# A change to a kernel

A Trainium2 kernel in raw Bass for eight cores. Each change is traced through the code before it is run; then its result is given, and at the end why.

## The inputs

From the reference program:

~~~python
D_MODEL = 1024
BATCH = 1
SEQ = 128
DEPTH = 1
DEC_BATCH = 1
DEC_SEQ = 1024
PAST_LEN = 128
GRID_W = 64
N_ATT_HEADS = 8
ATT_HEAD_DIM = 64
ATT_WIDTH = N_ATT_HEADS * ATT_HEAD_DIM
WIN_ROWS = 8
WIN_COLS = 16
N_ML_HEADS = 4
ML_HEAD_DIM = 128
ML_WIDTH = N_ML_HEADS * ML_HEAD_DIM
MIX_WIDTH = ATT_WIDTH + ML_WIDTH
N_GATES = 4 * N_ML_HEADS
PROJ_WIDTH = 3 * ATT_WIDTH + 4 * ML_WIDTH + N_GATES
ML_CHUNK = 64
D_FF = 2816
CONV_WIDTH = 3
ROPE_THETA = 10000.0
Q_BLOCK = 128
EPS = 1e-6
kernel_name = 'hybrid_natten_mlstm_prefix_dit_step'
_drawn_inputs = setup_inputs
def setup_inputs(seed: int = 0) -> dict:
    key = jax.random.key(seed)
    ks = jax.random.split(key, 26)
    f32 = jnp.float32
    def nrm(k, shape, s=1.0):
        return jax.random.normal(k, shape, f32) * s
    L = DEPTH
    i_bias = nrm(ks[0], (L, 2, 1, N_ML_HEADS), 0.1)
    f_bias = jnp.linspace(3.0, 6.0, N_ML_HEADS, dtype=f32) + nrm(ks[1], (L, 2, 1, N_ML_HEADS), 0.1)
    b_gate = jnp.concatenate([i_bias, f_bias], axis=2).reshape(L, N_GATES)
    return {
        'x_prompt': nrm(ks[2], (BATCH, SEQ, D_MODEL)),
        'x_sample': nrm(ks[3], (DEC_BATCH, DEC_SEQ, D_MODEL)),
        'cache_k': nrm(ks[4], (DEC_BATCH, L, PAST_LEN, N_ATT_HEADS, ATT_HEAD_DIM)),
        'cache_v': nrm(ks[5], (DEC_BATCH, L, PAST_LEN, N_ATT_HEADS, ATT_HEAD_DIM)),
        'state_C': nrm(ks[6], (DEC_BATCH, L, 2, N_ML_HEADS, ML_HEAD_DIM, ML_HEAD_DIM), 0.1),
        'state_n': nrm(ks[7], (DEC_BATCH, L, 2, N_ML_HEADS, ML_HEAD_DIM), 0.1),
        'state_m': nrm(ks[8], (DEC_BATCH, L, 2, N_ML_HEADS), 0.5),
        'c': nrm(ks[9], (DEC_BATCH, D_MODEL)),
        'c_ctx': nrm(ks[10], (D_MODEL,)),
        'w_mod': nrm(ks[11], (L, D_MODEL, 6 * D_MODEL), 0.5 * D_MODEL ** -0.5),
        'b_mod': nrm(ks[12], (L, 6 * D_MODEL), 0.02),
        'norm1_g': 1.0 + nrm(ks[13], (L, D_MODEL), 0.02),
        'norm2_g': 1.0 + nrm(ks[14], (L, D_MODEL), 0.02),
        'w_in': nrm(ks[15], (L, D_MODEL, PROJ_WIDTH), D_MODEL ** -0.5),
        'b_gate': b_gate,
        'q_norm_g': 1.0 + nrm(ks[16], (L, ATT_HEAD_DIM), 0.02),
        'k_norm_g': 1.0 + nrm(ks[17], (L, ATT_HEAD_DIM), 0.02),
        'rpb': nrm(ks[18], (L, N_ATT_HEADS, 2 * WIN_ROWS - 1, 2 * WIN_COLS - 1), 0.1),
        'ml_norm_g': 1.0 + nrm(ks[19], (L, ML_WIDTH), 0.02),
        'w_out': nrm(ks[20], (L, MIX_WIDTH, D_MODEL), MIX_WIDTH ** -0.5),
        'w_up': nrm(ks[21], (L, D_MODEL, 2 * D_FF), D_MODEL ** -0.5),
        'conv_w': nrm(ks[22], (L, CONV_WIDTH, 2 * D_FF), CONV_WIDTH ** -0.5),
        'conv_b': nrm(ks[23], (L, 2 * D_FF), 0.02),
        'w_down': nrm(ks[24], (L, D_FF, D_MODEL), D_FF ** -0.5),
    }
def setup_inputs(seed=0):
    import zlib
    import numpy as np
    out = dict(_drawn_inputs(seed))
    spreads = {}
    factors = {'cache_k': 4.542,
     'cache_v': 3.4,
     'state_C': 8.0,
     'state_n': 8.0,
     'state_m': 8.0,
     'norm2_g': 8.0,
     'q_norm_g': 8.0,
     'k_norm_g': 8.203,
     'rpb': 49.611,
     'ml_norm_g': 25.117,
     'conv_b': 8.0}
    for name, (base, spread) in spreads.items():
        noise = np.random.default_rng([zlib.crc32(name.encode()), seed]).standard_normal(out[name].shape)
        drawn = base * np.exp(spread * noise) if base else spread * noise
        out[name] = __import__('jax').numpy.asarray(drawn.astype(out[name].dtype))
    for name, factor in factors.items():
        out[name] = (out[name] * factor).astype(out[name].dtype)
    return out
~~~

## The kernel

This version passes the check below. Parts that the changes do not touch are left out, as marked.

~~~python
from contextlib import ExitStack
import concourse.bass as bass
from concourse import mybir
F32 = mybir.dt.float32
F32R = mybir.dt.float32r
ALU = mybir.AluOpType
ACT = mybir.ActivationFunctionType
AX = mybir.AxisListType
CORES = 8
P = 128
D = 1024
KT = D // P
# ... lines 13 to 17 left out
AH, AD = 8, 64
# ... lines 19 to 27 left out
BLK = 512
# ... lines 29 to 31 left out
OWN = STEP + 2
NEAR = 5 * P
TOK = 8 * P
TT = TOK // P
NT = NEAR // P
FAR = TOK - NEAR
CTX_AT = OWN - CTX
QT = OWN // 2
KEYS = NEAR + P
AT = KEYS // P
# ... lines 42 to 54 stand in the diff
    def mod(*blocks):
        out.extend(("m", b, k) for k in range(KT) for b in blocks)
    def weights(n):
        out.extend(("w", at[0] + i) for i in range(n))
# ... lines 59 to 75 stand in the diff
    return out
STREAM = stream_order()
PLACE = {e: n for n, e in enumerate(STREAM)}
SPLITS = sum(1 for e in STREAM if e[0] == "w")
IN_AT = [GATE_N + IN_N * n for n in range(7)]
OUT_AT = GATE_N + 7 * IN_N
# ... lines 82 to 106 stand in the diff
def mod_turn(b):
    return (MOD_ON_TENSOR if b in MOD_ON_TENSOR else MOD_ON_VECTOR).index(b)
# ... lines 109 to 112 left out
class Links:
    def __init__(self, eng, sem):
        self.eng, self.sem, self.k = eng, sem, 0
    def wait(self, ins):
        ins.then_inc(self.sem, 1)
        self.k += 1
        self.eng.wait_ge(self.sem, self.k)
class Weights:
    def __init__(self, nc, ctx, io):
# ... lines 122 to 128 stand in the diff
        self.late_hi, self.late_lo = sem("late_hi"), sem("late_lo")
        self.released = sem("released")
        self.more = ExitStack()
        self.loaded = 0
    def early(self, nc, ctx):
        self.hi = ctx.enter_context(nc.sbuf_tensor("high_slices", [P, S, BLK], F32R))
        self.lo = ctx.enter_context(nc.sbuf_tensor("low_slices", [P, S, BLK], F32R))
# ... lines 136 to 138 left out
    def grow(self, nc, ctx):
        self.raw_more = ctx.enter_context(nc.sbuf_tensor("more_raw_slices", [P, R_END - R, BLK], F32))
# ... lines 141 to 147 stand in the diff
        (hi, lo), at = (self.late_parts[0], at) if at < S_MIX else (self.late_parts[1], at - S_MIX)
        return hi[:, at:at + 2, :], lo[:, at:at + 2, :]
    def parts(self, i, cols=slice(0, BLK)):
        if i < OUT_AT:
            return self.hi[:, i % S, cols], self.lo[:, i % S, cols]
        hi, lo = self.late_pair(late_turn(i))
        return hi[:, i % 2, cols], lo[:, i % 2, cols]
    def load(self, sp, until):
        while 2 * self.loaded < min(until, len(STREAM)):
            q = self.loaded
            before = PAIR_BEFORE[q]
            for e in [] if before is None else STREAM[2 * before:2 * before + 2]:
                if e[0] == "w" and whole(e[1]):
                    sp.wait_ge(self.released, e[1] + 1)
                elif e[0] == "w":
                    self.wait_low(sp, e[1])
                elif e[1] in MOD_ON_TENSOR:
                    sp.wait_ge(self.mod_taken, mod_turn(e[1]) * KT + e[2] + 1)
                else:
                    sp.wait_ge(self.mod_used, mod_turn(e[1]) * KT + e[2] + 1)
            sp.dma_start(self.raw_at(2 * q, 2), self.io["stream"][:, 2 * q:2 * q + 2, :]).then_inc(self.raw_in[PAIR_SLOT[q]], 16)
            self.loaded += 1
# ... lines 170 to 179 left out
    def act(self, act, slices):
        for i in slices:
            raw = self.wait_raw(act, ("w", i))
            if i >= S:
                act.wait_ge(self.released, i - S + 1)
            act.activation(self.parts(i)[0], raw, ACT.Copy).then_inc(self.hi_act, 1)
    def low(self, eng, i):
        eng.wait_ge(self.hi_act, i + 1)
        hi, lo = self.parts(i)
        return eng.tensor_tensor(lo, self.raw_at(PLACE["w", i]), hi.bitcast(F32), ALU.subtract)
    def dve(self, dve, slices):
        for i in slices:
            if not early_on_pool(i):
                self.low(dve, i).then_inc(self.lo_dve, 1)
    def pool(self, pool, slices):
        for i in slices:
            if early_on_pool(i):
                self.low(pool, i).then_inc(self.lo_pool, 1)
# ... lines 198 to 215 left out
    mm = pe.matmul(out, a[0], b, start=first, stop=last)
# ... lines 217 to 221 left out
def block_of(k):
    return range(IN_AT[k], IN_AT[k] + IN_N)
COLS = {}
for _name, _n in (("c", KT), ("b_mod", 6 * KT), ("gains", 2 * KT), ("b_gate", 1), ("qk_gain", 2), ("ml_gain", MH), ("m_init", 1),
                  ("flag", 1), ("edge", 1), ("conv_w", 3 * 2 * FT), ("conv_b", 2 * FT)):
    COLS[_name] = slice(sum(s.stop - s.start for s in COLS.values()), sum(s.stop - s.start for s in COLS.values()) + _n)
# ... lines 228 to 232 left out
def project(nc, io, keep, w, right):
    with ExitStack() as ctx, ExitStack() as far:
        def sb(name, shape, dt=F32):
            return ctx.enter_context(nc.sbuf_tensor(name, shape, dt))
        def ps(name, n):
            return ctx.enter_context(nc.psum_tensor(name, [P, n], F32))
        def sem(name):
            return ctx.enter_context(nc.semaphore(name))
        cols, mats, modc = keep["cols"], keep["mats"], keep["mod"]
        w.early(nc, ctx)
        space = right.enter_context(nc.sbuf_tensor("tokens", [P, TT * (MW + MH * HD)], F32, side="right"))
        xT = space[:, 0:KT * TOK].rearrange("p (k n) -> p k n", k=KT)
        keep["k_ml"] = k_ml = space[:, 0:TT * MW].rearrange("p (t n) -> p t n", t=TT)
        keep["v_ml"] = v_ml = space[:, TT * MW:].rearrange("p (t h n) -> p t h n", t=TT, h=MH)
        h_far = far.enter_context(nc.sbuf_tensor("pj_h_far", [P, KT, 2, FAR], F32R, side="right"))
# ... lines 248 to 258 stand in the diff
        ak_norm = [scratch[:, 4 * HP * OWN + j * AW:4 * HP * OWN + (j + 1) * AW] for j in range(2)]
        ak_sq = scratch[:, 4 * HP * OWN + 2 * AW:4 * HP * OWN + 3 * AW]
        lf, li, run, row_tmp = (scratch[0:RW, j * TOK:(j + 1) * TOK] for j in range(4))
        gain = sb("pj_gain", [P, KT])
        csilu = keep["csilu"]
        acc = [sb(f"pj_mod_acc{j}", [P, BLK]) for j in range(2)]
# ... lines 265 to 271 stand in the diff
        res = sb("pj_own_result", [RW, 3, OWN])
        nat = sb("pj_own_rows", [RW, 3, 2 * P])
        tiny = sb("pj_tiny", [RW, 8])
        two = ps("pj_two", 2 * BLK)
        rows = ps("pj_rows", 2 * BLK)
        unit = [ps(f"pj_unit{j}", BLK) for j in range(3)]
# ... lines 278 to 289 stand in the diff
        scaled = sem("pj_scaled")
        h_hi = sem("pj_h_hi")
        far_shifted = sem("pj_far_shifted")
        h_lo_near = sem("pj_h_lo_near")
        h_lo_far = sem("pj_h_lo_far")
# ... lines 295 to 303 left out
        kv_done = sem("pj_kv_done")
# ... lines 305 to 327 left out
        KV_BANKS = 5
        ones, ident = keep["ones"], mats[:, MATS["ident"]]
        def near_or_far(k, t):
            if t < NT:
                return [h_near[:, k, part, t * P:(t + 1) * P] for part in range(2)]
# ... lines 333 to 351 stand in the diff
            for t in range(NT):
                pool.wait_ge(ak_summed, t + 1)
                link.wait(pool.tensor_scalar(ak_sum[:, t, :], ak_sum[:, t, :], 1.0 / AD, EPS, ALU.mult, ALU.add))
                pool.tensor_tensor(ak_sum[:, t, :], ak_sum[:, t, :], half[:, :], ALU.pow).then_inc(ak_rstd, 1)
            pool.wait_ge(context_in, 32)
        def wait_kv(eng, b, t):
            if t == TT - 1:
                eng.wait_ge(w.released, IN_AT[b] + KT)
            else:
# ... lines 361 to 369 stand in the diff
            a = [rows[:, 0:BLK], rows[:, BLK:], unit[0][:, :], spare[:, :]] if b == MO else [two[:, 0:BLK], two[:, BLK:], unit[1][:, :], unit[2][:, :]]
# ... lines 371 to 382 left out
        def _(pe):
            def mod_slices(b, ks):
                for k in ks:
                    raw = w.wait_raw(pe, ("m", b, k))
                    pe.matmul(mod_row_bank(b), csilu[:, k:k + 1], raw, start=(k == 0), stop=(k == KT - 1)).then_inc(w.mod_taken, 1)
            def mod_columns(*blocks):
                if blocks[0]:
                    pe.wait_ge(mod_read, blocks[0])
                if blocks[-1] in MOD_ON_TENSOR:
                    pe.wait_ge(mod_row, mod_turn(blocks[-1]) + 1)
                for b in blocks:
                    if b not in MOD_ON_TENSOR:
                        pe.wait_ge(w.mod_used, (mod_turn(b) + 1) * KT)
# ... lines 396 to 410 stand in the diff
            mod_columns(0, 1)
            def gate_product(out, tokens, k, h, first, last):
# ... lines 413 to 429 stand in the diff
                        w.wait_low(pe, IN_AT[b] + k)
                    mm = three(pe, bank, near_or_far(k, t), w.parts(IN_AT[b] + k), k == 0, k == KT - 1)
                    if last:
                        mm.then_inc(w.released, 1)
                return mm
# ... lines 435 to 455 left out
            def ak_turn(t):
# ... lines 457 to 459 left out
                for hp in range(HP):
# ... lines 461 to 482 stand in the diff
                pe.wait_ge(own_rows, 1)
                for t in range(1, TT):
                    pe.transpose(rows[:, (t - 1) * RW:t * RW], run[:, t * P:(t + 1) * P], ident[0:RW, 0:RW])
                for t in range(2):
# ... lines 487 to 503 stand in the diff
            pe.wait_ge(own_sum, 8)
# ... lines 505 to 509 left out
            for t in range(NT):
# ... lines 511 to 514 left out
                if t == 0:
                    for at, bank in rms_cuts():
                        mm = pe.matmul(bank, mats[:, MATS["swap"]], keep["q_ml"][:, :, :].rearrange("p h n -> p (h n)")[:, at], start=True, stop=True)
# ... lines 518 to 525 stand in the diff
                wait_bank(NT + t)
                mm = token_tile(AV, t, token_bank(NT + t), t == NT - 1)
                if t < NT - 1:
# ... lines 529 to 534 stand in the diff
            act.dma_start(cols[:, :], io["cols"]).then_inc(cols_in, 16)
# ... lines 536 to 568 stand in the diff
                wait_kv(act, MV, t)
                act.wait_ge(ones_set, 2)
                act.activation(v_ml[:, t, :, 0:MD], kv_bank(n).rearrange("p (h n) -> p h n", h=MH), ACT.Copy).then_inc(kv_read, 1)
# ... lines 572 to 580 left out
            link.wait(act.activation(row_tmp, row_tmp, ACT.Exp, scale=-1.0))
# ... lines 582 to 600 stand in the diff
            take_k(TT - 1)
# ... lines 602 to 647 left out
        def _(dve):
            link = Links(dve, vec_link)
            dve.memset(keep["eps"][:, :], EPS)
            dve.memset(half[:, :], -0.5)
            dve.memset(ones[:, :], 1.0).then_inc(ones_set, 1)
            dve.memset(nat[:, :, :], 0.0)
            dve.memset(keep["qT"][AD:P, 0, :, :], 0.0)
            dve.memset(keep["qT"][0:AD, 1, :, :], 0.0)
            dve.wait_ge(silu_c, 1)
            def mod_block(b, ks=range(KT)):
                turn = mod_turn(b)
                to = acc[turn % 2][:, :]
                if turn >= 2 and ks[0] == 0:
                    dve.wait_ge(cols_done, MOD_ON_VECTOR[turn - 2] + 1)
                for k in ks:
                    raw = w.wait_raw(dve, ("m", b, k))
                    if k == 0:
                        dve.tensor_scalar(to, raw, csilu[:, 0:1], None, ALU.mult).then_inc(w.mod_used, 1)
                    else:
                        dve.wait_ge(w.mod_used, turn * KT + k)
                        dve.scalar_tensor_tensor(out=to, in0=raw, scalar=csilu[:, k:k + 1], in1=to, op0=ALU.mult, op1=ALU.add).then_inc(w.mod_used, 1)
            for j in range(KT // 2):
# ... lines 670 to 672 left out
                dve.tensor_tensor(sq_sum[j % 2], sq[0], sq[1], ALU.add).then_inc(added, 1)
            def mod_take(*blocks):
                dve.wait_ge(cols_done, blocks[-1] + 1)
# ... lines 676 to 736 stand in the diff
            dve.memset(run[:, 0:OWN], 0.0)
            link.wait(dve.tensor_reduce(tiny[:, 0:1], li[:, OWN:], AX.X, ALU.max))
            link.wait(dve.tensor_tensor(tiny[:, 2:3], tiny[:, 0:1], tiny[:, 1:2], ALU.max))
# ... lines 740 to 749 left out
            link.wait(dve.tensor_tensor(res[:, 2, :], res[:, 2, :], res[:, 1, :], ALU.add))
            dve.tensor_copy(nat[0:RB, :, 0:OWN], res[0:RB, :, :])
            dve.tensor_copy(nat[RB:RW, :, 0:OWN], res[RB:RW, :, ::-1]).then_inc(own_rows, 1)
            dve.wait_ge(own_exp, 5)
# ... lines 754 to 760 stand in the diff
                    dve.wait_ge(k_rope, t)
                x = k_raw[t % 2].rearrange("p (h g a f) -> p h g a f", h=MH, g=2, a=2)
                y = k_ml[:, t, :].rearrange("p (h g a f) -> p h g a f", h=MH, g=2, a=2)
                z = k_tmp.rearrange("p (h g a f) -> p h g a f", h=MH, g=2, a=2)
                c = cos[:, t:t + 1, :, :].to_broadcast([P, MH, 2, 32])
                s = sin[:, t:t + 1, :, :].to_broadcast([P, MH, 2, 32])
                for a in range(2):
                    dve.tensor_tensor(y[:, :, :, a, :], x[:, :, :, a, :], c, ALU.mult)
                    op = dve.tensor_tensor(z[:, :, :, a, :], x[:, :, :, 1 - a, :], s, ALU.mult)
                link.wait(op)
                for a in range(2):
                    op = dve.tensor_tensor(y[:, :, :, a, :], y[:, :, :, a, :], z[:, :, :, a, :], ALU.add if a else ALU.subtract)
                op.then_inc(k_rope, 1)
            rope(0)
            rope(1)
# ... lines 776 to 795 stand in the diff
                    dve.tensor_tensor(to(c), to(c), bank[:, OWN:2 * OWN], ALU.add).then_inc(own_sum, 1)
# ... lines 797 to 820 left out
            link.wait(dve.tensor_tensor(q[:, :, :], q[:, :, :], angles("cos_q", MH), ALU.mult))
            dve.tensor_tensor(flat, flat, q_tmp, ALU.add)
# ... lines 823 to 831 stand in the diff
            for b in range(2):
                at = slice(AD * b, AD * b + AD)
                dve.scalar_tensor_tensor(out=keep["qT"][at, b, :, :].rearrange("p h n -> p (h n)"), in0=q_raw[at], scalar=q_gain[at, 0:1],
# ... lines 835 to 844 stand in the diff
        def sb(name, shape, dt=F32):
            return ctx.enter_context(nc.sbuf_tensor(name, shape, dt))
        def sem(name):
            return ctx.enter_context(nc.semaphore(name))
        cols, mats, ones, pick = keep["cols"], keep["mats"], keep["ones"], keep["pick"]
        ident = mats[:, MATS["ident"]]
        k_ml, v_ml, q_ml, kT, v_at, qT, rows, w_cols = (keep[n] for n in ("k_ml", "v_ml", "q_ml", "kT", "v_at", "qT", "rows", "w_cols"))
# ... lines 852 to 866 left out
        bias = [sb(f"mx_bias{j}", [P, KEYS]) for j in range(3)]
        prob = [sb(f"mx_prob{j}", [P, KEYS]) for j in range(3)]
        probT = [kw[j][:, 0:AT, 0:QT] for j in range(2)]
        acc = keep["mod_acc"] = [keep[name][:, :, :].rearrange("p h n -> p (h n)")[:, 0:BLK] for name in ("q_ml", "o_gate")]
# ... lines 871 to 1066 left out
            def weights(n):
                act.wait_ge(dm_done, n + 1)
                act.activation(dm[n % 2][:, :, :], dm[n % 2][:, :, :], ACT.Exp).then_inc(w_done, 1)
# ... lines 1070 to 1219 left out
        def sb(name, shape, dt=F32):
            return ctx.enter_context(nc.sbuf_tensor(name, shape, dt))
        def sem(name):
            return ctx.enter_context(nc.semaphore(name))
        w.grow(nc, ctx)
        cols, modc, mixed = keep["cols"], keep["mod"], keep["mix"]
        xo = sb("fi_x", [P, KT, OWN])
        x1 = sb("fi_x1", [P, KT, OWN])
        sq = xn = y = sb("fi_y", [P, KT, OWN])
        rstd = sb("fi_rstd", [P, OWN])
        gain = sb("fi_gain", [P, KT])
# ... lines 1231 to 1241 left out
        x_in = sem("fi_x_in")
        x1_done = sem("fi_x1_done")
        squared = sem("fi_squared")
# ... lines 1245 to 1247 left out
        rstd_done = sem("fi_rstd_done")
# ... lines 1249 to 1432 left out
            dve.scalar_tensor_tensor(out=gain[:, :], in0=modc[:, SC2 * KT:(SC2 + 1) * KT], scalar=1.0, in1=cols[:, COLS["gains"]][:, KT:2 * KT],
                                     op0=ALU.add, op1=ALU.mult)
# ... lines 1435 to 1509 left out
    lo, hi = LAT, 0
# ... lines 1511 to 1514 left out
        lo, hi = min(lo, rs * GRID_W + cs), max(hi, (rs + WIN_ROWS - 1) * GRID_W + cs + WIN_COLS)
    lo, hi = min(lo, a), max(hi, e)
# ... lines 1517 to 1520 left out
    before, after = np.arange(a - 1, -1, -1), np.arange(e, LAT)
# ... lines 1522 to 1526 left out
    mask_i, mask_f = np.zeros((RW, TOK), f), np.zeros((RW, TOK), f)
    cos, sin = np.ones((TOK, 2, 32), f), np.zeros((TOK, 2, 32), f)
    at = np.arange(TOK)
    if core < LATENT_CORES:
        tokens = token_lists(core)
# ... lines 1532 to 1538 left out
        own = (at >= CTX_AT) & (at < OWN)
# ... lines 1540 to 1548 left out
    pairs = np.kron(np.eye(2, dtype=f), np.ones((AD, AD), f))
    mats = np.concatenate([eye, eye[partner], pairs, own_t(cos).reshape(P, OWN), (own_t(sin) * sign).reshape(P, OWN)], axis=1)
    pick = np.zeros((RW, 2 * MH, P), f)
# ... lines 1552 to 1555 left out
    return {"mask_i": mask_i, "mask_f": mask_f, "cos": tile(cos), "sin": tile(sin), "mats": mats, "pick": pick,
            "causal": causal.reshape(2, 2, P, OWN).transpose(2, 0, 1, 3)}
# ... lines 1558 to 1563 left out
        tokens = token_lists(core)
# ... lines 1565 to 1568 left out
        at = np.nonzero((kr >= rs) & (kr < rs + WIN_ROWS) & (kc >= cs) & (kc < cs + WIN_COLS))
# ... lines 1570 to 1581 left out
    part = lambda n: w_mod[:, n * D:(n + 1) * D]
    order = (1, 0, 2, 4, 3, 5)
    mod = [slices(part(n)) for n in order]
    b_mod = [by_partition(a["b_mod"][0, n * D:(n + 1) * D]) for n in order]
    mod = np.concatenate([m[half * KT:(half + 1) * KT] for half in range(2) for m in mod[:2]] + mod[2:])
# ... lines 1587 to 1589 left out
    for place, first in ((0, 0), (RB, 2 * MH), (64, MH), (64 + RB, 3 * MH)):
        gate_cols[:, place:place + MH] = w_in[:, 7 * BLK + first:7 * BLK + first + MH]
        b_gate[place:place + MH, 0] = a["b_gate"][0, first:first + MH]
    gates = gate_cols.reshape(GATE_N, KT // GATE_N, P, P).transpose(0, 2, 1, 3).reshape(GATE_N, P, BLK)
# ... lines 1594 to 1597 left out
    weights = np.concatenate([gates] + [slices(col(n)) for n in (mv, mk, mq, mo, aq, ak, av)] + [slices(w_out), slices(up), slices(a["w_down"][0])])
# ... lines 1599 to 1601 left out
    gains = np.concatenate([by_partition(a["norm1_g"][0]), by_partition(a["norm2_g"][0])], axis=1)
# ... lines 1603 to 1619 left out
        xT = np.ascontiguousarray(x.T.reshape(KT, P, TOK).transpose(1, 0, 2))
        cols = np.concatenate([by_partition(a["c"][0] if latent else a["c_ctx"]), b_mod, gains, b_gate, qk, by_partition(a["ml_norm_g"][0]),
                               m_init if latent else np.zeros((P, 1), f), np.full((P, 1), 1 if latent else 0, f),
                               np.full((P, 1), 1 if latent else 0, f), conv_w, by_partition(a["conv_b"][0])], axis=1)
# ... lines 1624 to 1630 left out
        keep = {}
# ... lines 1632 to 1663 left out
    io = {name[3:]: nc.dram_tensor(name, a.shape, _mybir.dt.from_np(a.dtype), kind="ExternalInput").ap() for name, a in maps[0].items()}
    for name, shape in OUTS.items():
        io[name] = nc.dram_tensor(f"out_{name}", shape, _mybir.dt.float32, kind="ExternalOutput").ap()
# ... lines 1667 to 1669 left out
    last = LATENT_CORES - 1
# ... lines 1671 to 1677 left out
~~~

## The check

Each version is built for the chip and then run in the instruction-level simulator with its race detector on. The run must end, and the outputs must be finite and agree with the reference within bounds. A version can fail by a data race, a semaphore race, a deadlock, NaN or inf, wrong values, a read of memory that it has not written, or a refusal by the build. The simulator fills memory that was never written with NaN and refuses most reads of bytes that still belong to an earlier tile. The race detector takes semaphore waits and drains, with what follows from them, as order. Queue order serves between TensorE's matmuls and transposes, except in the row-tile case below; on another engine it does not order a compute instruction's write after an earlier compute instruction's read, whatever the distance. It also counts as data races, when nothing orders them, two engines on one PSUM bank and 32-partition quadrant, reads included; two matmuls from different row tiles of one tiling mode into one bank and quadrant; and two Pool instructions in which different Q7 cores both read or both write the same 16 partitions, the cores being counted from each operand's start partition. A wait on an engine's compute instruction covers its earlier compute instructions. Most reads of SBUF or PSUM bytes last written under another tensor's name are refused, padding included.

## Change 1, to the kernel above

~~~diff
--- before.py
+++ after.py
@@ -42,13 +42,14 @@
 RW = 36
 RB = 32
 DIRS = ((0, 0), (1, RB))
+FAR_RING = 4
 SC1, SH1, G1, SC2, SH2, G2 = range(6)
 MOD_BLOCKS = 6 * D // BLK
 GATE_N, IN_N, UP_BLOCKS, DOWN_N = 2, KT, 2 * FF // BLK, FT
 MV, MK, MQ, MO, AQ, AK, AV = range(7)
-MOD_ON_TENSOR = (1, 3)
+MOD_ON_TENSOR = (1,)
 S, S_MIX, S_END = 9, 10, 14
-R, R_END = 12, 26
+R, R_END, R_START = 12, 26, 12
 WHOLE = (KT - 2, KT - 1)
 def stream_order():
     out, at = [], [0]
@@ -59,17 +60,18 @@
         at[0] += n
     mod(0, 1)
     weights(GATE_N + IN_N // 2)
-    mod(2, 3)
+    mod(2)
     weights(IN_N // 2)
+    mod(3)
     mod(4)
     mod(5)
     weights(IN_N)
     mod(6)
     mod(7)
+    weights(4 * IN_N)
     mod(8)
-    weights(4 * IN_N)
+    weights(IN_N)
     mod(9)
-    weights(IN_N)
     mod(10)
     mod(11)
     weights(2 * KT + UP_BLOCKS * KT + 2 * DOWN_N)
@@ -82,25 +84,25 @@
 UP_AT = OUT_AT + 2 * KT
 OUT_ORDER = [*range(HP, KT), *range(HP)]
 DOWN_AT = UP_AT + UP_BLOCKS * KT
-def pair_slots(pairs, grow):
-    slot, before, fresh, oldest, made = [], [], [], [], 0
+def pair_slots(pairs, rings):
+    slot, before, last = [], [], {}
     for q in range(pairs):
-        for at, n in grow:
-            if q == at:
-                fresh.extend(range(made, n))
-                made = n
-        before.append(None if fresh else oldest.pop(0))
-        slot.append(fresh.pop(0) if fresh else slot[before[q]])
-        oldest.append(q)
+        ring = next(ring for at, ring in reversed(rings) if q >= at)
+        slot.append(min(ring, key=lambda n: last.get(n, n - len(ring) - pairs)))
+        before.append(last.get(slot[q]))
+        last[slot[q]] = q
     return slot, before
 def whole(i):
     return UP_AT <= i < DOWN_AT and (i - UP_AT) % KT in WHOLE
 LATE_PAIRS = [i for i in range(OUT_AT, SPLITS, 2) if not whole(i)]
 def late_turn(i):
     return LATE_PAIRS.index(i - i % 2)
+RAW_START = PLACE["m", 4, 0] // 2
 RAW_END = (PLACE["w", OUT_AT + S_MIX] + R) // 2
-PAIR_SLOT, PAIR_BEFORE = pair_slots((len(STREAM) + 1) // 2, ((0, R // 2), (RAW_END, R_END // 2)))
-LATE_SLOT, LATE_BEFORE = pair_slots(len(LATE_PAIRS), ((0, S_MIX // 2), (S_MIX // 2, S_END // 2)))
+RAW_PLACES = range(R // 2)
+START_PLACES = range(R_END // 2, (R_END + R_START) // 2)
+PAIR_SLOT, PAIR_BEFORE = pair_slots((len(STREAM) + 1) // 2, ((0, [*START_PLACES, *RAW_PLACES]), (RAW_START, RAW_PLACES), (RAW_END, range(R_END // 2))))
+LATE_SLOT, LATE_BEFORE = pair_slots(len(LATE_PAIRS), ((0, range(S_MIX // 2)), (S_MIX // 2, range(S_END // 2))))
 def mod_at(part, k):
     return k // 4 * 2 * 4 + part * 4 + k % 4 if part in (SC1, SH1) else part * KT + k
 MOD_ON_VECTOR = [b for b in range(MOD_BLOCKS) if b not in MOD_ON_TENSOR]
@@ -122,7 +124,7 @@
         self.io = io
         self.raw = ctx.enter_context(nc.sbuf_tensor("raw_slices", [P, R, BLK], F32))
         sem = lambda name: ctx.enter_context(nc.semaphore(name))
-        self.raw_in = [sem(f"raw_in{j}") for j in range(R_END // 2)]
+        self.raw_in = [sem(f"raw_in{j}") for j in range((R_END + R_START) // 2)]
         self.mod_used, self.mod_taken = sem("mod_used"), sem("mod_taken")
         self.hi_act = sem("hi_act")
         self.lo_dve, self.lo_pool = sem("lo_dve"), sem("lo_pool")
@@ -141,7 +143,11 @@
         self.late_parts.append([ctx.enter_context(nc.sbuf_tensor(name, [P, S_END - S_MIX, BLK], F32R)) for name in ("more_high_slices", "more_low_slices")])
     def raw_at(self, place, n=1):
         at = 2 * PAIR_SLOT[place // 2] + place % 2
-        ring, at = (self.raw, at) if at < R else (self.raw_more, at - R)
+        if at >= R_END:
+            half = R_START // 2
+            ring, at = self.raw_start[(at - R_END) // half], (at - R_END) % half
+        else:
+            ring, at = (self.raw, at) if at < R else (self.raw_more, at - R)
         return ring[:, at:at + n, :] if n > 1 else ring[:, at, :]
     def late_pair(self, q):
         at = 2 * LATE_SLOT[q]
@@ -248,11 +254,14 @@
         far.close()
         keep["kT"] = kT = right.enter_context(nc.sbuf_tensor("keysT", [P, HP, KEYS], F32, side="right"))
         keep["v_at"] = v_at = right.enter_context(nc.sbuf_tensor("values", [P, AT, AW], F32, side="right"))
+        w.raw_start = [x.rearrange("p (n m) -> p n m", m=BLK) for x in (kT[:, :, :].rearrange("p h n -> p (h n)"), v_at[:, :, :].rearrange("p t n -> p (t n)"))]
         h_near = sb("pj_h_near", [P, KT, 2, NEAR], F32R)
         scratch = sb("pj_scratch", [P, 4096])
-        sq = [scratch[:, j * TOK:(j + 1) * TOK] for j in range(2)]
-        rstd = scratch[:, 2 * TOK:3 * TOK]
-        sq_sum = [scratch[:, 3 * TOK:4 * TOK], rstd]
+        sq = [scratch[:, j * NEAR:(j + 1) * NEAR] for j in range(2)]
+        sq_sum = [scratch[:, (2 + j) * NEAR:(3 + j) * NEAR] for j in range(2)]
+        rstd = scratch[:, 4 * NEAR:4 * NEAR + TOK]
+        far_sq = [scratch[:, j * FAR:(j + 1) * FAR] for j in range(FAR_RING)]
+        far_sum = scratch[:, FAR_RING * FAR:(FAR_RING + 1) * FAR]
         k_raw = [scratch[:, j * BLK:(j + 1) * BLK] for j in range(2)]
         k_tmp = scratch[:, 2 * BLK:3 * BLK]
         q_raw, q_tmp, rms_sq, rms_r = (scratch[:, j * HP * OWN:(j + 1) * HP * OWN] for j in range(4))
@@ -265,7 +274,7 @@
         q_gain = sb("pj_q_gain", [P, 1])
         cos = sb("pj_cos", [P, TT, 2, 32])
         sin = sb("pj_sin", [P, TT, 2, 32])
-        mod_rows = [x[0:1, :, :, :].rearrange("p t g f -> p (t g f)") for x in (cos, sin)]
+        mod_row_at = cos[0:1, :, :, :].rearrange("p t g f -> p (t g f)")
         half = sb("pj_half", [P, AH])
         ak_sum = sb("pj_ak_sum", [P, NT, AH])
         own = sb("pj_own_scan", [RW, 2, OWN])
@@ -278,12 +287,21 @@
         spare = ps("pj_spare", BLK)
         cols_in = sem("pj_cols_in")
         small_in = sem("pj_small_in")
-        x_in = [sem(f"pj_x_in{j}") for j in range(4)]
+        near_in = [sem(f"pj_near_in{j}") for j in range(4)]
+        far_in = [sem(f"pj_far_in{j}") for j in range(4)]
         silu_c = sem("pj_silu_c")
         squared = sem("pj_squared")
         added = sem("pj_added")
         summed = sem("pj_summed")
         rstd_done = sem("pj_rstd_done")
+        far_squared = sem("pj_far_squared")
+        far_added = sem("pj_far_added")
+        far_summed = sem("pj_far_summed")
+        far_rstd = sem("pj_far_rstd")
+        far_scaled = sem("pj_far_scaled")
+        far_hi = sem("pj_far_hi")
+        gained = sem("pj_gained")
+        h_set = sem("pj_h_set")
         mod_row = sem("pj_mod_row")
         cols_done = sem("pj_cols_done")
         mod_read = sem("pj_mod_read")
@@ -333,19 +351,18 @@
             return [h_far[:, k, part, t * P - NEAR:(t + 1) * P - NEAR] for part in range(2)]
         @block.sync
         def _(sp):
+            def load_x(j, tokens, done):
+                sp.dma_start(xT[:, 2 * j:2 * j + 2, tokens], io["xT"][:, 2 * j:2 * j + 2, tokens]).then_inc(done[j], 16)
             for j in range(4):
-                sp.dma_start(xT[:, 2 * j:2 * j + 2, :], io["xT"][:, 2 * j:2 * j + 2, :]).then_inc(x_in[j], 16)
+                load_x(j, slice(0, NEAR), near_in)
+            w.load(sp, PLACE["m", 4, 0])
+            for j in range(4):
+                load_x(j, slice(NEAR, TOK), far_in)
             w.load(sp, PLACE["m", 10, 0] + R)
         @block.gpsimd
         def _(pool):
             link = Links(pool, pool_link)
-            def low_far(k):
-                pool.wait_ge(far_shifted, k + 1)
-                pool.tensor_tensor(h_far[:, k, 1, :], xT[:, k, NEAR:], h_far[:, k, 0, :].bitcast(F32), ALU.subtract).then_inc(h_lo_far, 1)
-            w.pool(pool, range(6))
-            for k in range(KT):
-                low_far(k)
-                w.pool(pool, {5: [7], 7: [9]}.get(k, []))
+            w.pool(pool, range(GATE_N + KT))
             pool.wait_ge(w.released, IN_AT[MK] + KT)
             pool.dma_start(kT[:, :, NEAR:], io["cache_kT"]).then_inc(context_in, 16)
             pool.dma_start(v_at[:, NT, :], io["cache_v"]).then_inc(context_in, 16)
@@ -361,9 +378,9 @@
                 eng.wait_ge(kv_done, (TT - 1) * (b - MV) + t + 1)
         def mod_out(blocks):
             at = slice(4 * blocks[0], 4 * blocks[-1] + 4)
-            return (spare if blocks[0] < 9 else two)[:, at], at
+            return (spare if blocks[0] < 8 else two)[:, at], at
         def mod_row_bank(b):
-            return (unit[0], spare)[mod_turn(b)][0:1, :]
+            return unit[0][0:1, :]
         def kv_bank(n):
             return (unit[0][:, :], unit[1][:, :], unit[2][:, :], two[:, 0:BLK], two[:, BLK:])[n % KV_BANKS]
         def own_banks(b):
@@ -396,15 +413,14 @@
                     row = b in MOD_ON_TENSOR
                     for j in range(4):
                         at = slice(j * P, (j + 1) * P)
-                        part = mod_rows[mod_turn(b)][:, at] if row else acc[mod_turn(b) % 2][:, at]
+                        part = mod_row_at[:, at] if row else acc[mod_turn(b) % 2][:, at]
                         mm = pe.matmul(mod_out((b,))[0][:, j:j + 1], part, ones[0:1 if row else P, 0:1], start=True, stop=True)
                     mm.then_inc(cols_done, 1)
             pe.wait_ge(ones_set, 1)
             pe.wait_ge(silu_c, 1)
             for j in range(KT // 2):
                 pe.wait_ge(added, j + 1)
-                for c in range(2):
-                    at = slice(c * BLK, (c + 1) * BLK)
+                for at in (slice(0, BLK), slice(BLK, NEAR)):
                     mm = pe.matmul(two[:, at], ones[:, :], sq_sum[j % 2][:, at], start=(j == 0), stop=(j == KT // 2 - 1))
                 mm.then_inc(summed, 1)
             mod_slices(1, range(KT))
@@ -413,17 +429,23 @@
                 i = k // 4
                 at = slice(k % 4 * P, k % 4 * P + P)
                 return three(pe, out, w.parts(i, at), (h[:, k, 0, tokens], h[:, k, 1, tokens]), first, last)
-            def gates(ks):
+            def gates_near(ks):
                 for k in ks:
                     if k % 4 == 0:
                         w.wait_low(pe, k // 4)
                     pe.wait_ge(h_lo_near, k + 1)
                     gate_product(rows[:, 0:BLK], slice(0, BLK), k, h_near, k == 0, k == KT - 1)
                     gate_product(rows[:, BLK:NEAR], slice(BLK, NEAR), k, h_near, k == 0, False)
+            def gates_far():
+                for k in range(KT):
                     pe.wait_ge(h_lo_far, k + 1)
                     mm = gate_product(rows[:, NEAR:TOK], slice(0, FAR), k, h_far, False, k == KT - 1)
                     if k % 4 == 3:
                         mm.then_inc(w.released, 1)
+            def sum_far():
+                pe.wait_ge(far_added, KT - 1)
+                pe.wait_ge(mod_read, 4)
+                pe.matmul(spare[:, P:P + FAR], ones[:, :], far_sum, start=True, stop=True).then_inc(far_summed, 1)
             def token_tile(b, t, bank, last, ks=range(KT)):
                 for k in ks:
                     if t == 0:
@@ -461,22 +483,24 @@
                     mm = pe.transpose(unit[1 + t % 2][:, hp * P:(hp + 1) * P], ak_norm[t % 2][:, hp * P:(hp + 1) * P], ident)
                 mm.then_inc(ak_turned, 1)
             first, rest = range(KT // 2), range(KT // 2, KT)
-            pe.wait_ge(mod_read, 2)
-            mod_slices(3, range(3))
             for k in first:
-                gates([k])
-                for t in range(3):
+                pe.wait_ge(h_lo_near, k + 1)
+                for t in range(KV_BANKS):
                     token_tile(MV, t, kv_bank(t), False, [k])
-                if k == 0:
-                    mod_slices(3, range(3, 5))
-                if k == 1:
-                    mod_slices(3, range(5, KT))
-                    mod_columns(2, 3)
-            for t in range(3, KV_BANKS):
-                token_tile(MV, t, kv_bank(t), False, first)
-            gates(rest)
-            for t in range(KV_BANKS):
-                token_tile(MV, t, kv_bank(t), False, rest).then_inc(kv_done, 1)
+                if k < 2:
+                    gates_near([k])
+            mod_columns(2, 3)
+            gates_near([2, 3])
+            for k in rest:
+                pe.wait_ge(h_lo_near, k + 1)
+                for t in range(KV_BANKS):
+                    mm = token_tile(MV, t, kv_bank(t), False, [k])
+                    if k == KT - 1:
+                        mm.then_inc(kv_done, 1)
+                if k == KT // 2 + 1:
+                    sum_far()
+                gates_near([k])
+            gates_far()
             kv_block(MV, KV_BANKS)
             def turn_weights():
                 pe.wait_ge(weigh, 1)
@@ -487,17 +511,17 @@
                     mm = pe.transpose(rows[:, (TT - 1 + t) * RW:(TT + t) * RW], nat[:, 0, t * P:(t + 1) * P], ident[0:RW, 0:RW])
                 mm.then_inc(turned, 1)
             def beside_keys(t):
-                for blocks, at in (((4,), 1), ((5,), 2), ((6,), 4), ((7,), 5), ((8,), TT - 1)):
+                for b, at in ((4, 1), (5, 4), (6, 5), (7, TT - 1)):
                     if t == at:
-                        mod_columns(*blocks)
-                if t == 2:
+                        mod_columns(b)
+                if t == 3:
                     turn_weights()
             kv_block(MK, 0, beside_keys)
             pe.wait_ge(kv_read, 2 * TT - 1)
             own_block(MQ)
             pe.wait_ge(kv_read, 2 * TT)
             pe.wait_ge(turned_read, 1)
-            pe.wait_ge(mod_read, 9)
+            pe.wait_ge(mod_read, 8)
             own_block(MO)
             pe.wait_ge(own_sum, 4)
             own_block(AQ)
@@ -518,8 +542,6 @@
                     mm.then_inc(swap_done, 1)
                 if t == 2:
                     rms_sums()
-                if t == 3:
-                    mod_columns(9)
                 if t >= 2:
                     ak_turn(t - 2)
             for t in range(NT):
@@ -529,6 +551,10 @@
                     mm.then_inc(av_done, 1)
                 if t < 2:
                     ak_turn(NT - 2 + t)
+                if t == 1:
+                    mod_columns(8)
+                if t == NT - 1:
+                    mod_columns(9)
         @block.scalar
         def _(act):
             link = Links(act, act_link)
@@ -536,33 +562,56 @@
             act.wait_ge(cols_in, 16)
             act.activation(csilu[:, :], cols[:, COLS["c"]], ACT.Silu).then_inc(silu_c, 1)
             for k in range(KT):
-                act.wait_ge(x_in[k // 2], 16)
+                act.wait_ge(near_in[k // 2], 16)
                 if k >= 2:
                     act.wait_ge(added, k // 2)
-                act.activation(sq[k % 2], xT[:, k, :], ACT.Square).then_inc(squared, 1)
-            def mod_row_out(b):
-                act.wait_ge(w.mod_taken, (mod_turn(b) + 1) * KT)
-                act.activation(mod_rows[mod_turn(b)], mod_row_bank(b), ACT.Copy).then_inc(mod_row, 1)
+                act.activation(sq[k % 2], xT[:, k, 0:NEAR], ACT.Square).then_inc(squared, 1)
             act.wait_ge(summed, KT // 2)
-            link.wait(act.activation(rstd, two[:, :], ACT.Ln, scale=1.0 / D, bias=keep["eps"][:, 0:1]))
-            act.activation(rstd, rstd, ACT.Exp, scale=-0.5).then_inc(rstd_done, 1)
-            mod_row_out(1)
-            w.act(act, range(6))
-            def high_h(k):
+            link.wait(act.activation(rstd[:, 0:NEAR], two[:, 0:NEAR], ACT.Ln, scale=1.0 / D, bias=keep["eps"][:, 0:1]))
+            act.activation(rstd[:, 0:NEAR], rstd[:, 0:NEAR], ACT.Exp, scale=-0.5).then_inc(rstd_done, 1)
+            act.wait_ge(w.mod_taken, KT)
+            act.activation(mod_row_at, mod_row_bank(1), ACT.Copy).then_inc(mod_row, 1)
+            def set_h(k, tokens, hi, hi_done, done):
+                at = dict(scale=gain[:, k:k + 1], bias=modc[:, mod_at(SH1, k):mod_at(SH1, k) + 1])
+                act.activation(hi[:, k, 0, :], xT[:, k, tokens], ACT.Identity, **at).then_inc(hi_done, 1)
+                act.wait_ge(hi_done, k + 1)
+                act.activation(xT[:, k, tokens], xT[:, k, tokens], ACT.Identity, **at).then_inc(done, 1)
+            def near(k):
                 act.wait_ge(scaled, k + 1)
-                shift = modc[:, mod_at(SH1, k):mod_at(SH1, k) + 1]
-                act.activation(h_near[:, k, 0, :], xT[:, k, 0:NEAR], ACT.Identity, bias=shift).then_inc(h_hi, 1)
-                far = xT[:, k, NEAR:]
-                act.activation(h_far[:, k, 0, :], far, ACT.Identity, bias=shift).then_inc(h_hi, 1)
-                act.wait_ge(h_hi, 2 * k + 2)
-                act.activation(far, far, ACT.Identity, bias=shift).then_inc(far_shifted, 1)
-            for k in range(KT // 2):
-                high_h(k)
-            mod_row_out(3)
-            for k in range(KT // 2, KT):
-                high_h(k)
-                w.act(act, [k + 2])
-            for to, name in ((li, "mask_i"), (lf, "mask_f"), (mats[:, :], "mats"), (cos[:, :, :, :], "cos"), (sin[:, :, :, :], "sin"), (keep["pick"][:, :, :], "pick")):
+                act.wait_ge(gained, k // (KT // 2) + 1)
+                set_h(k, slice(0, NEAR), h_near, h_hi, h_set)
+            def square_far(k):
+                act.wait_ge(far_in[k // 2], 16)
+                if k >= FAR_RING:
+                    act.wait_ge(far_added, max(k - FAR_RING, 1))
+                act.activation(far_sq[k % FAR_RING], xT[:, k, NEAR:], ACT.Square).then_inc(far_squared, 1)
+            w.act(act, range(3))
+            near(0)
+            w.act(act, range(3, 5))
+            near(1)
+            w.act(act, [5])
+            near(2)
+            near(3)
+            for to, name in ((mats[:, :], "mats"), (cos[:, :, :, :], "cos"), (sin[:, :, :, :], "sin"), (keep["pick"][:, :, :], "pick")):
+                act.dma_start(to, io[name]).then_inc(small_in, 16)
+            w.act(act, range(GATE_N + KT // 2, GATE_N + KT))
+            for k in range(FAR_RING):
+                square_far(k)
+            near(4)
+            near(5)
+            square_far(4)
+            square_far(5)
+            near(6)
+            square_far(6)
+            square_far(7)
+            near(7)
+            act.wait_ge(far_summed, 1)
+            link.wait(act.activation(rstd[:, NEAR:], spare[:, P:P + FAR], ACT.Ln, scale=1.0 / D, bias=keep["eps"][:, 0:1]))
+            act.activation(rstd[:, NEAR:], rstd[:, NEAR:], ACT.Exp, scale=-0.5).then_inc(far_rstd, 1)
+            for k in range(KT):
+                act.wait_ge(far_scaled, k + 1)
+                set_h(k, slice(NEAR, TOK), h_far, far_hi, far_shifted)
+            for to, name in ((li, "mask_i"), (lf, "mask_f")):
                 act.dma_start(to, io[name]).then_inc(small_in, 16)
             def take_v(t):
                 n = t
@@ -582,19 +631,18 @@
             act.activation(row_tmp, row_tmp, ACT.Ln, bias=1.0).then_inc(soft_out, 1)
             take_v(2)
             take_v(3)
+            for t in range(4, TT - 1):
+                take_v(t)
+            w.act(act, block_of(MK))
+            take_v(TT - 1)
             act.wait_ge(state_m, 1)
             act.activation(run[:, OWN:], li[:, OWN:], ACT.Exp, bias=tiny[:, 3:4]).then_inc(weigh, 1)
             for j in range(2):
                 act.activation(keep["rows"][:, 3 * OWN + j:3 * OWN + j + 1], tiny[:, 1:2], ACT.Exp, bias=tiny[:, 3:4]).then_inc(own_exp, 1)
-            take_v(4)
             act.wait_ge(own_rows, 1)
             act.activation(keep["rows"][:, 0:OWN], nat[:, 1, 0:OWN], ACT.Copy, scale=-1.0).then_inc(own_exp, 1)
             act.activation(keep["rows"][:, OWN:2 * OWN], nat[:, 1, 0:OWN], ACT.Exp, scale=-1.0, bias=tiny[:, 4:5]).then_inc(own_exp, 1)
             act.activation(keep["rows"][:, 2 * OWN:3 * OWN], nat[:, 2, 0:OWN], ACT.Exp, scale=-1.0).then_inc(own_exp, 1)
-            for t in range(5, TT - 1):
-                take_v(t)
-            w.act(act, block_of(MK))
-            take_v(TT - 1)
             for t in range(TT - 1):
                 take_k(t)
             w.act(act, block_of(MQ))
@@ -676,61 +724,79 @@
                 bank, at = mod_out(blocks)
                 dve.tensor_tensor(modc[:, at], bank, cols[:, COLS["b_mod"]][:, at], ALU.add).then_inc(mod_read, len(blocks))
             def scale(k):
-                dve.scalar_tensor_tensor(out=xT[:, k, :], in0=xT[:, k, :], scalar=gain[:, k:k + 1], in1=rstd, op0=ALU.mult, op1=ALU.mult)\
-                   .then_inc(scaled, 1)
-            def low_h(k):
-                dve.wait_ge(h_hi, 2 * k + 1)
-                shift = modc[:, mod_at(SH1, k):mod_at(SH1, k) + 1]
-                dve.scalar_tensor_tensor(out=h_near[:, k, 1, :], in0=xT[:, k, 0:NEAR], scalar=shift, in1=h_near[:, k, 0, :].bitcast(F32),
-                                         op0=ALU.add, op1=ALU.subtract).then_inc(h_lo_near, 1)
+                dve.tensor_tensor(xT[:, k, 0:NEAR], xT[:, k, 0:NEAR], rstd[:, 0:NEAR], ALU.mult).then_inc(scaled, 1)
+            def scale_far(k):
+                dve.tensor_tensor(xT[:, k, NEAR:], xT[:, k, NEAR:], rstd[:, NEAR:], ALU.mult).then_inc(far_scaled, 1)
+            def low_near(k):
+                dve.wait_ge(h_set, k + 1)
+                dve.tensor_tensor(h_near[:, k, 1, :], xT[:, k, 0:NEAR], h_near[:, k, 0, :].bitcast(F32), ALU.subtract).then_inc(h_lo_near, 1)
+            def low_far(k):
+                dve.wait_ge(far_shifted, k + 1)
+                dve.tensor_tensor(h_far[:, k, 1, :], xT[:, k, NEAR:], h_far[:, k, 0, :].bitcast(F32), ALU.subtract).then_inc(h_lo_far, 1)
+            def add_far(ks):
+                for k in ks:
+                    dve.wait_ge(far_squared, k + 1)
+                    if k > 1:
+                        dve.wait_ge(far_added, k - 1)
+                    dve.tensor_tensor(far_sum, far_sum if k > 1 else far_sq[0], far_sq[k % FAR_RING], ALU.add).then_inc(far_added, 1)
             def gain_of(part):
                 mod_take(2 * part, 2 * part + 1)
                 dve.wait_ge(mod_read, 2 * part + 2)
                 at = slice(part * KT // 2, (part + 1) * KT // 2)
                 sc1 = mod_at(SC1, at.start)
-                link.wait(dve.scalar_tensor_tensor(out=gain[:, at], in0=modc[:, sc1:sc1 + KT // 2], scalar=1.0, in1=cols[:, COLS["gains"]][:, at],
-                                                   op0=ALU.add, op1=ALU.mult))
-            mod_block(0)
-            w.dve(dve, range(4))
+                dve.scalar_tensor_tensor(out=gain[:, at], in0=modc[:, sc1:sc1 + KT // 2], scalar=1.0, in1=cols[:, COLS["gains"]][:, at],
+                                         op0=ALU.add, op1=ALU.mult).then_inc(gained, 1)
+            mod_block(0, range(3))
+            dve.wait_ge(rstd_done, 1)
+            for k in range(3, KT):
+                scale(k - 3)
+                mod_block(0, [k])
+            for k in range(KT - 3, KT):
+                scale(k)
+            w.dve(dve, range(3))
             gain_of(0)
-            dve.wait_ge(rstd_done, 1)
-            scale(0)
-            scale(1)
-            low_h(0)
-            w.dve(dve, range(4, 6))
+            low_near(0)
+            w.dve(dve, range(3, 6))
             mod_block(2, range(1))
-            scale(2)
-            low_h(1)
+            low_near(1)
             mod_block(2, range(1, 3))
-            scale(3)
-            low_h(2)
+            low_near(2)
             mod_block(2, range(3, 5))
-            low_h(3)
+            low_near(3)
             mod_block(2, range(5, KT))
+            w.dve(dve, range(GATE_N + KT // 2, GATE_N + KT))
+            mod_block(3)
             gain_of(1)
-            for k in range(KT // 2, KT):
-                scale(k)
-                if k > KT // 2:
-                    low_h(k - 1)
-                    w.dve(dve, [k + 1])
-            low_h(KT - 1)
-            w.dve(dve, range(KT + 1, GATE_N + KT))
+            low_near(4)
+            add_far(range(1, 4))
+            low_near(5)
+            add_far(range(4, 6))
+            low_near(6)
+            add_far(range(6, KT))
+            low_near(7)
+            mod_block(4, range(4))
+            dve.wait_ge(far_rstd, 1)
+            scale_far(0)
+            for k in range(1, KT):
+                scale_far(k)
+                low_far(k - 1)
+            low_far(KT - 1)
             dve.wait_ge(h_lo_near, KT)
-            dve.wait_ge(h_hi, 2 * KT)
             dve.wait_ge(h_lo_far, KT)
             dve.memset(v_ml[:, :, :, MD:HD], 1.0).then_inc(ones_set, 1)
-            mod_block(4)
-            mod_block(5)
+            mod_block(4, range(4, KT))
             dve.wait_ge(small_in, SMALL)
             dve.wait_ge(w.released, GATE_N)
             bias = cols[:, COLS["b_gate"]]
             dve.scalar_tensor_tensor(out=li[:, :], in0=rows[0:RW, :], scalar=bias[0:RW], in1=li[:, :], op0=ALU.add, op1=ALU.add)
             link.wait(dve.tensor_scalar(run[:, :], rows[64:64 + RW, :], bias[64:64 + RW], None, ALU.add))
             dve.scalar_tensor_tensor(out=row_tmp, in0=run[:, :], scalar=-1.0, in1=run[:, :], op0=ALU.mult, op1=ALU.max).then_inc(soft_in, 1)
+            mod_block(5, range(4))
             dve.wait_ge(soft_out, 1)
             link.wait(dve.scalar_tensor_tensor(out=run[:, :], in0=run[:, :], scalar=0.0, in1=row_tmp, op0=ALU.min, op1=ALU.subtract))
             link.wait(dve.tensor_tensor(lf[:, :], run[:, :], lf[:, :], ALU.mult))
             link.wait(dve.tensor_tensor_scan(run[:, OWN:], lf[:, OWN:], lf[:, OWN:], 0.0, ALU.add, ALU.min))
+            w.dve(dve, block_of(MK))
             dve.tensor_tensor(tiny[:, 1:2], run[:, TOK - 1:TOK], cols[0:RW, COLS["m_init"]], ALU.add)
             link.wait(dve.tensor_tensor(li[:, OWN:], li[:, OWN:], lf[:, OWN:], ALU.subtract))
             link.wait(dve.tensor_tensor(li[:, OWN:], li[:, OWN:], run[:, OWN:], ALU.add))
@@ -754,7 +820,7 @@
             inter = keep["rows"][:, OWN:2 * OWN]
             dve.tensor_scalar(inter, inter, cols[0:RW, COLS["flag"]], None, ALU.mult)
             dve.tensor_copy(keep["m_out"][:, :], tiny[:, 2:3])
-            w.dve(dve, block_of(MK))
+            mod_block(5, range(4, KT))
             def rope(t):
                 dve.wait_ge(kv_read, TT + t + 1)
                 if t:
@@ -776,20 +842,18 @@
             mod_take(4)
             mod_block(6)
             rope(2)
-            mod_take(5)
+            rope(3)
             dve.wait_ge(turned, 1)
             dve.tensor_copy(keep["w_cols"][:, :, :], rows[:, 0:(TT + 1) * RW].rearrange("p (t r) -> p t r", r=RW)).then_inc(turned_read, 1)
+            mod_take(5)
             mod_block(7)
-            rope(3)
             rope(4)
+            rope(5)
             mod_take(6)
-            mod_block(8)
-            rope(5)
-            mod_take(7)
             rope(6)
             w.dve(dve, block_of(MQ))
             rope(7)
-            mod_take(8)
+            mod_take(7)
             def add_own(b, to):
                 for c, bank in enumerate(own_banks(b)):
                     dve.wait_ge(own_read, (MQ, MO, AQ).index(b) * 4 + c + 1)
@@ -823,9 +887,10 @@
             dve.wait_ge(own_sum, 12)
             dve.tensor_tensor(rms_sq, q_raw, q_raw, ALU.mult).then_inc(rms_in, 1)
             scale_ak(0)
+            mod_block(8, range(4))
             sum_ak(1)
             scale_ak(1)
-            mod_block(9)
+            mod_block(8, range(4, KT))
             sum_ak(2)
             scale_ak(2)
             dve.wait_ge(rms_rstd, 1)
@@ -835,10 +900,12 @@
                                          in1=rms_r[at], op0=ALU.mult, op1=ALU.mult)
             sum_ak(3)
             scale_ak(3)
-            mod_take(9)
             w.dve(dve, block_of(AV))
             sum_ak(4)
             scale_ak(4)
+            mod_block(9)
+            mod_take(8)
+            mod_take(9)
 UNITS = AH * 2
 def mix(nc, io, keep, w):
     with ExitStack() as ctx:
~~~

### Trace

1. Hunks in order.
- Constants: `FAR_RING = 4`, `MOD_ON_TENSOR = (1,)`, `R_START = 12`. `S = 9` is unchanged.
- `stream_order`: mod 2, mod 3 and mods 8 to 9 move.
- `pair_slots` is rewritten; new places 13 to 18 are added.
- `raw_in` grows to 19; `raw_at` gains `raw_start`, a view of `kT` and `v_at`.
- `project` buffers: scratch is re-cut; `mod_row_at` lies in `cos`; semaphores are added for far and near.
- SP: near x, then the stream up to m4, then far x.
- Pool: `low_far` goes; `w.pool(pool, range(GATE_N + KT))`.
- PE: `gates` splits into `gates_near` and `gates_far`; `sum_far` into `spare`; the MV order is new.
- ACT: `set_h`, `near`, `square_far`; weights are split in a new order.
- DVE: near and far scaling, `add_far`, moved mod blocks, moved `w.dve`.

2. Pair slots. Stream places: mods 0 and 1 take 0 to 15, weights 0 to 5 take 16 to 21, m2 takes 22 to 29, weights 6 to 9 take 30 to 33, m3 takes 34 to 41, m4 starts at 42. `RAW_START` = 21. Unused places have key `n - 12 - pairs`, so the smallest n goes first: pairs 0 to 5 get slots 0 to 5, pairs 6 to 11 get 13 to 18, pairs 12 to 17 get 0 to 5, pairs 18 to 20 get 13 to 15. Pair 21 takes slot 0 with before = 12. At `RAW_END`, slots 6 to 12 are unused and go first. Largest index is 18 against 19 semaphores. Consistent.

3. `raw_at` for slot 13: at = 26, giving `raw_start[0]` at 0; slot 15 gives 4; slot 16 gives 32 - 26 = 6, so `raw_start[1]` at 0; slot 18 ends at 5. `kT` holds 4 * 768 = 3072 floats, or 6 slices; `v_at` holds 6 * 512 = 3072. In bounds.

4. `far.close()` stands before `kT` and `v_at` on the same side, so they lie on `h_far` (8 * 2 * 384 = 6144 floats, and 3072 + 3072 = 6144). Can `h_far` be written over unread raw slices? The far `set_h` on ACT waits `far_scaled`; DVE issues that after `mod_block(3)`, its last read of pairs 18 to 20, and after its own lows. PE's m1 reads are covered by `act.wait_ge(w.mod_taken, KT)`. Pool's lows of weights 0 to 5 come before PE's waits up to k = 5, and `sum_far` follows those, which ACT awaits through `far_summed`. The overwrite is ordered, provided these waits are reached.

5. Near path. Squares wait `near_in`; `sq` reuse waits `added`. PE sums columns 0 to 640 of `two`; ACT reads them and posts `rstd_done`; DVE scales. `gain_of(0)` follows `mod_columns(0, 1)` through `cols_done` 2 and posts `gained` 1. `near(0)` waits `scaled` 1 and `gained` 1. In `set_h`, the in-place write waits `hi_done` k + 1, so it follows the read. `low_near` waits `h_set`. `mod_row_at` is read by PE before `gained`, and ACT's DMA into `cos` comes after `near(3)`. Ordered.

6. Weight split ring. Does each ACT split find its slot free? ACT's lines in order: `w.act(act, range(3))`, `near(0)`, `w.act(act, range(3, 5))`, `near(1)`, `w.act(act, [5])`, `near(2)`, `near(3)`, four DMAs, then `w.act(act, range(GATE_N + KT // 2, GATE_N + KT))`, which is range(6, 10). In `act`: `if i >= S: act.wait_ge(self.released, i - S + 1)`. For i = 6, 7 and 8 there is no wait. For i = 9, 9 >= 9 holds, so ACT waits for `released` >= 1. Weight 9 uses slot 9 % 9 = 0, that of weight 0, so the wait is real.

7. Who posts the first `released`? Before the change, `gates([k])` ran the far product inside the loop, and at k = 3 `mm.then_inc(w.released, 1)` fired in the first half. Now `gates_near` posts nothing. The post at `k % 4 == 3` sits only in `gates_far`. `token_tile` posts only if `last`, and every MV call ahead of `gates_far` passes False. The posts of later blocks come after `gates_far()`. So the first `released` needs `gates_far` at k = 3.

8. Can PE reach `gates_far`? PE's order: the `first` loop for k = 0 to 3, `mod_columns(2, 3)`, `gates_near([2, 3])`, the `rest` loop for k = 4 to 7, then `gates_far()`. At k = 4 PE does `pe.wait_ge(h_lo_near, 5)`. That comes from DVE's `low_near(4)`, which waits `h_set` 5, posted by ACT's `near(4)`. `near(4)` stands on ACT's queue after `square_far(0..3)`, themselves after the weight 9 split.

9. The cycle: ACT at weight 9 waits for `released` 1; PE must pass `h_lo_near` 5 before it can post that; `h_lo_near` 5 needs ACT's `near(4)`, behind the blocked wait. A second cycle closes it too: `token_tile` at k = 7 waits the low part of `IN_AT[0] + 7` = 9, and `low` waits `hi_act` 10. `gates_far` also waits `h_lo_far`, from far `set_h`, later still on ACT.

10. Could a left-out line post `released` earlier? The whole of `gates_near`, `gates_far` and `token_tile` beyond its first lines is printed, as is the PE sequence from `first, rest` to `gates_far`. The left-out part of `three` served the old code, where its matmul's increment was added by the caller; an extra increment there would break the passing count of two for gates and eight per block. The only other holder of the count, `self.released`, is awaited elsewhere and not incremented.

11. Remaining places, briefly. SP reaches pair 20 by waiting on the low parts of weights 0 and 1, which are done before the stall, and then loads far x. `far_sum` reuse has `far_added` waits, and `square_far(4)` waits `far_added` 1. `spare[:, P:P + FAR]` follows `mod_read` 4, so DVE's read of that bank is done. `mod_block(3)` is turn 2 in `acc[0]` and waits `cols_done` 1. No ordering fault turned up before the stall point.

12. Weighing. The raw ring aliasing `h_far` is the boldest change, and the waits order it. The slot of weight 9 is not: its release was moved behind the work that needs it. This holds on every schedule, since all the waits lie in fixed queue order. The forecast is that ACT, PE, and then DVE and Pool stop for ever during the MV block.

Verdict before the run: it deadlocks (chance of passing: 3 in 100).

### Result

The version deadlocked.

~~~text
DeadlockException: Deadlock detected!
simulate(): machine quiescent with 13 timeline(s) still parked — deadlock:
  Core 0: ACT waits for PE, PE waits for DVE, DVE waits for ACT.
  Core 0: ACT is stuck at I-1505 (Activation, kernel.py:191): released (Sem126) is 0 and must be >= 1. PE I-562 (Matmult, kernel.py:227) would add 1, but comes 102 instructions after I-448, where PE is stuck; 205 more instructions would add to it.
  Core 0: PE is stuck at I-448 (EventSemaphore, just before kernel.py:225): pj_h_lo_near (Sem156) is 4 and must be >= 5. DVE I-1969 (TensorTensor, kernel.py:732) would add 1, but DVE is stuck at it; 3 more instructions would add to it.
  Core 0: DVE is stuck at I-1969 (TensorTensor
~~~

## Trying a fix

Steps 6 to 9 found it: ACT I-1505 wants `released` 1, PE I-448 wants `h_lo_near` 5, DVE I-1969 wants `h_set` 5. Step 9's second cycle means that moving the split alone fails; PE's MV product for k = 7 must also follow `gates_far`.

~~~diff
--- before.py
+++ after.py
@@ -493,4 +493,7 @@
             gates_near([2, 3])
             for k in rest:
+                if k == KT - 1:
+                    gates_near([k])
+                    gates_far()
                 pe.wait_ge(h_lo_near, k + 1)
                 for t in range(KV_BANKS):
@@ -500,6 +503,6 @@
                 if k == KT // 2 + 1:
                     sum_far()
-                gates_near([k])
-            gates_far()
+                if k < KT - 1:
+                    gates_near([k])
             kv_block(MV, KV_BANKS)
             def turn_weights():
@@ -595,5 +598,5 @@
             for to, name in ((mats[:, :], "mats"), (cos[:, :, :, :], "cos"), (sin[:, :, :, :], "sin"), (keep["pick"][:, :, :], "pick")):
                 act.dma_start(to, io[name]).then_inc(small_in, 16)
-            w.act(act, range(GATE_N + KT // 2, GATE_N + KT))
+            w.act(act, range(GATE_N + KT // 2, S))
             for k in range(FAR_RING):
                 square_far(k)
@@ -612,4 +615,5 @@
                 act.wait_ge(far_scaled, k + 1)
                 set_h(k, slice(NEAR, TOK), h_far, far_hi, far_shifted)
+            w.act(act, range(S, GATE_N + KT))
             for to, name in ((li, "mask_i"), (lf, "mask_f")):
                 act.dma_start(to, io[name]).then_inc(small_in, 16)
@@ -765,5 +769,5 @@
             low_near(3)
             mod_block(2, range(5, KT))
-            w.dve(dve, range(GATE_N + KT // 2, GATE_N + KT))
+            w.dve(dve, range(GATE_N + KT // 2, S))
             mod_block(3)
             gain_of(1)
@@ -782,4 +786,5 @@
                 low_far(k - 1)
             low_far(KT - 1)
+            w.dve(dve, range(S, GATE_N + KT))
             dve.wait_ge(h_lo_near, KT)
             dve.wait_ge(h_lo_far, KT)
~~~

The first nine splits need no release. `near(4)` to `near(7)` and the far path then run, `gates_far` posts `released` 1 and 2, and only afterwards is weight 9 needed. Its low part finds ACT past the far rows on either engine. SP's pair 25 waits for it, but `mod_block(4)` needs only pairs 21 to 24. No space or count grows. The main risk is a second fault among the moved mod blocks, above all 8 and 9 in bank `two`, whose neighbours are partly left out. Chance of passing: 69 in 100.

The patched version passed the check.

In the patched version the split of weight 9 and the MV product for k = 7 both come after the far rows. That both had to move, with `S = 9` kept, follows from the printed order; neither move was run without the other. The patch cures the fault by reordering alone. PE now finishes the five MV tiles after `gates_far`, not ahead of it as the change had them. Bank `two` for mods 8 and 9 caused no failure. The move of DVE's call was not tested alone, and the patched version was not run on a chip.

## Why change 1 failed

A semaphore wait holds its engine's queue until the count arrives, as the check's message shows. A ring slot's release must therefore not depend on work queued behind the wait for it. Before the change, the gate loop posted its first increment at k = 3, and ACT split weight 9 only after `high_h(7)`. After it, the first post stood in `gates_far`, behind PE's wait for `h_lo_near` 5, while the split stood ahead of `near(4)`, which that count needs. These waits are in the program itself, so a chip would hang too; the Trainium skill's page on debugging hangs lists an unsatisfiable set of semaphore waits as a cause.

The trace in hindsight. Steps 6 to 9 decided it.

Step 9's "A second cycle closes it too" describes a wait at k = 7 that PE never reached. The failing run does not show it, but the printed order bears it out: `w.wait_low` for weight 9 stood ahead of `gates_far()`. That is why the patched version moves PE's work as well as ACT's split.

Step 10 leans on the left-out lines of `three`; the message settles that doubt, since `released` is 0. The ordering claims in steps 4, 5 and 11 rest on the printed waits and, for the low parts, on `wait_low` and `early_on_pool`, whose bodies are left out; the patched version's pass agrees with them.

To carry over. When the work that releases a ring slot is moved later in one engine's queue, find the first item that reuses a slot, and check that its wait does not stand ahead of anything the releasing engine needs first.
